# A change to a kernel

A Trainium2 kernel in raw Bass. Each change is traced through the code before it is run; then its result is given, and at the end why.

## The inputs

From the reference program:

~~~python
D_MODEL = 2048
BATCH = 1
SEQ = 256
DEPTH = 2
MEM_LEN = 256
MEM_HEADS = 4
MEM_HEAD_DIM = 128
MEM_WIDTH = MEM_HEADS * MEM_HEAD_DIM
MIX_WIDTH = D_MODEL - MEM_WIDTH
POOL_WINDOWS = (2, 4, 8, 16)
N_POOL_GROUPS = len(POOL_WINDOWS)
POOL_GROUP_DIM = MIX_WIDTH // N_POOL_GROUPS
DIFF_HEADS = 12
DIFF_QK_DIM = 64
DIFF_V_DIM = 2 * DIFF_QK_DIM
ROPE_DIM = DIFF_QK_DIM // 4
ROPE_THETA = 500000.0
Q_BLOCK = 128
D_FF = 5632
CONV_WIDTH = 3
LN_EPS = 1e-5
RMS_EPS = 1e-6
DEEPNORM_ALPHA = (2.0 * DEPTH) ** 0.25
DEEPNORM_BETA = (8.0 * DEPTH) ** -0.25
N_POOL_LAYERS = (DEPTH + 1) // 2
N_DIFF_LAYERS = DEPTH // 2
POOL_IN_WIDTH = MIX_WIDTH + MEM_WIDTH
DIFF_IN_WIDTH = 3 * MIX_WIDTH + MEM_WIDTH
kernel_name = 'hybrid_pool_diffattn_deepnorm'
~~~

The reference program's inputs, by name, type and shape:

~~~text
x: float32 [1, 256, 2048]
mem: float32 [1, 256, 2048]
positions: int32 [1, 256]
pool_w_in: float32 [1, 2048, 2048]
pool_w: float32 [1, 4, 384, 384]
pool_scale: float32 [1, 1536]
diff_w_in: float32 [1, 2048, 5120]
diff_lambda_q1: float32 [1, 64]
diff_lambda_k1: float32 [1, 64]
diff_lambda_q2: float32 [1, 64]
diff_lambda_k2: float32 [1, 64]
diff_subln_g: float32 [1, 128]
mem_w_kv: float32 [2, 2048, 1024]
w_out: float32 [2, 2048, 2048]
ln1_g: float32 [2, 2048]
ln1_b: float32 [2, 2048]
ffn_w_up: float32 [2, 2048, 11264]
ffn_conv_w: float32 [2, 3, 11264]
ffn_conv_b: float32 [2, 11264]
ffn_w_down: float32 [2, 5632, 2048]
ln2_g: float32 [2, 2048]
ln2_b: float32 [2, 2048]
~~~

## The kernel

This version passes the check below. Parts that the changes do not touch are left out, as marked.

~~~python
import math
from contextlib import ExitStack
import numpy as np
import concourse.bass as bass
from concourse import mybir
F32 = mybir.dt.float32
F32R = mybir.dt.float32r
I32 = mybir.dt.int32
ALU = mybir.AluOpType
ACT = mybir.ActivationFunctionType
AX = mybir.AxisListType
P = 128
DEPTH = 2
S = 256
TT = S // P
D = 2048
KT = D // P
MEM_HEADS = 4
MEM_W = 512
MIX = D - MEM_W
MIX_T = MIX // P
# ... lines 22 to 26 left out
QK = 64
ROPE_HALF = 8
ROPE_THETA = 500000.0
D_FF = 5632
FF_T = D_FF // P
CHUNK = 512
PIECE = 4
SLOTS = 4
# ... lines 35 to 41 stand in the diff
LAM_INIT = 0.8 - 0.6 * math.exp(-0.3 * 1)
RSQRT_MAGIC, RSQRT_STEP, RSQRT_CENTRE = 1595932665.0, 0.703952253, 2.38924456
MASKED = -1e30
PAD = max(WINDOWS)
CONV_COLS = 2 * FF_T
LN_COL = 4 * CONV_COLS
SCALE_COL = LN_COL + 4 * KT
TABLE = SCALE_COL + MIX_T
POOL_ORDER = (3, 2, 1, 0)
# ... lines 51 to 53 left out
OUT_PIECES = ((3, 2, 1, 0), (3, 0, 1, 2))
# ... lines 55 to 57 left out
QK_PAIRS = [(w, half) for w in DIFF_ORDER if w == 9 or w < 6 for half in range(2)]
# ... lines 59 to 64 left out
MEM_PARTS = ((0, 1), (1, 2), (2, 4), (4, 6), (6, 8), (8, 12), (12, 16))
# ... lines 66 to 74 left out
class Stream:
    def __init__(self, before, chunks, pieces, width=CHUNK):
        self.chunks, self.pieces, self.width = chunks, pieces, width
        self.first = before.first + before.chunks * before.pieces if before else 0
# ... lines 79 to 82 left out
    def granule(self, c, k, j):
        return c * (self.pieces * PIECE) + ((self.first + k) * PIECE + j)
# ... lines 85 to 90 left out
    def split_at(self, k, j):
        return (self.half0 + k) % HALVES * PIECE + j
# ... lines 93 to 97 left out
    def used(self, c):
        return self.granule(c, self.pieces, 0)
class Order:
    def __init__(self, eng, sem):
        self.eng, self.sem, self.count, self.steps = eng, sem, 0, 0
    def then(self, ins):
        ins.then_inc(self.sem, 1)
        self.count = self.count + 1
        self.steps += 1
    def wait(self):
        self.eng.wait_ge(self.sem, self.count)
    def done(self, ins):
        self.then(ins)
        self.wait()
def build(nc, a):
    ctx = ExitStack()
    def sb(name, shape, dt=F32, stack=ctx):
        return stack.enter_context(nc.sbuf_tensor(name, shape, dt))
    def sem(name):
        return ctx.enter_context(nc.semaphore(name))
    raw = sb("raw", [P, SLOTS, PIECE * CHUNK])
    w_hi = sb("w_hi", [P, HALVES * PIECE, CHUNK], F32R)
    w_lo = sb("w_lo", [P, HALVES * PIECE, CHUNK], F32R)
    x_tok = sb("x_tok", [P, TT, D])
    conv = sb("conv", [P, 2, 2, 512])
    gb = sb("gb", [P, 2, CHUNK])
    table = sb("table", [P, DEPTH, TABLE])
    ident = sb("ident", [P, P])
# ... lines 126 to 133 stand in the diff
    rs_u = sb("rs_u", [P, TT, HEADS])
# ... lines 135 to 141 stand in the diff
    subln = sb("subln", [P, 1])
    steps16 = sb("steps16", [P, PAD], I32)
    pool_fix = sb("pool_fix", [P, len(WINDOWS), PAD])
    pos_i = sb("pos_i", [P, TT], I32)
    trig = sb("trig", [P, 7, TT, ROPE_HALF])
    def region(name, parts):
        stack = ExitStack()
        made = [sb(f"{name}_{n}", shape, dt, stack) for n, shape, dt in parts]
        stack.close()
        return made
    split_x = ("xT", [P, KT, 2, S], F32R)
    xT, act = region("ffn", [split_x, ("act", [P, FF_T, 2, S], F32R)])
    _, kvbuf, qmT0, memT, mem_raw, x_raw = region("memory", [
        split_x, ("kv", [P, 8, 512], F32), ("qmT", [P, MEM_HEADS, S], F32), ("memT", [P, KT, 2, S], F32R),
        ("mem", [P, KT, S], F32), ("x", [P, KT, S], F32)])
    _, _, _, dT, pool_h, pool_a, pool_b, probs0 = region("pool", [
        split_x, ("kv", [P, 8, 512], F32), ("qmT", [P, MEM_HEADS, S], F32), ("dT", [P, MIX_T, 2, S], F32R),
        ("h", [P, 4, PAD + S], F32), ("a", [P, 4, PAD + S], F32), ("b", [P, 4, PAD + S], F32),
        ("probs", [P, 2, TT, S], F32)])
    _, h_tok, qkT, qmT1, kv1, probs1, scores, square, rot = region("diff", [
# ... lines 162 to 173 stand in the diff
        return acc[:, bass.ds(b, 1), lo:hi].rearrange("p a n -> p (a n)")
    def two(ap):
        return ap.rearrange("p (k s) -> p k s", k=2)
    def stage_place(b):
        return conv[:, b // 2 % 2, b % 2, :]
    s_kv = Stream(None, 4, 4)
    s_pool_in = Stream(s_kv, 4, 4)
    s_pool_w = Stream(s_pool_in, 1, 3, MIX // 4)
    s_out0 = Stream(s_pool_w, 4, 4)
    s_up0 = Stream(s_out0, 2 * FF_CHUNKS, 4)
    s_down0 = Stream(s_up0, 4, FF_T // PIECE)
    s_diff = Stream(s_down0, DIFF_W // CHUNK, 4)
# ... lines 186 to 191 stand in the diff
    hi_made = sem("hi_made")
    lo_made = sem("lo_made")
    granule_used = sem("granule_used")
# ... lines 195 to 204 left out
    out_gb_loaded = sem("out_gb_loaded")
    stages = ["x", "mem", "ln1_0", "ln2_0", "ln1_1", "pool_mix", "diff_mix", "mem_o0", "mem_o1"]
    banked = {s: sem(f"{s}_banked") for s in stages}
# ... lines 208 to 214 stand in the diff
    mem_probs = [sem(f"mem_probs{l}") for l in range(2)]
    mem_pT = [sem(f"mem_pT{l}") for l in range(2)]
    mem_pT_copied = [sem(f"mem_pT_copied{l}") for l in range(2)]
# ... lines 218 to 224 stand in the diff
    silu_made = [sem(f"silu_made{l}") for l in range(2)]
    product_made = [sem(f"product_made{l}") for l in range(2)]
# ... lines 227 to 231 left out
    rotated, qk_banked, qk_copied = sem("rotated"), sem("qk_banked"), sem("qk_copied")
    scored, shifted, exped, mixed = sem("scored"), sem("shifted"), sem("exped"), sem("mixed")
# ... lines 234 to 240 stand in the diff
        def load_piece(st, c, k, w, col, piece=None):
            free = st.slot_split(c, k)
            if not (isinstance(free, int) and free <= 0):
                sp.wait_ge(lo_made, free)
            r = (k if piece is None else piece) * PIECE * P
            src = w[r:r + PIECE * P, bass.ds(col, st.width)].rearrange("(j p) n -> p j n", p=P)
            dst = raw[:, k % SLOTS, :].rearrange("p (j n) -> p j n", n=CHUNK)[:, :, 0:st.width]
            sp.dma_start(dst, src).then_inc(piece_loaded[k % SLOTS], 16)
        def load_chunk(st, c, w, col, pieces=None):
            for k in range(st.pieces):
                load_piece(st, c, k, w, col, pieces[k] if pieces else None)
        def load_rows(l, n, n_ln, c):
            sp.wait_ge(gb_free, 4 * n_ln + 1 + c)
            for i, name in enumerate((f"ln{n + 1}_g", f"ln{n + 1}_b")):
                sp.dma_start(gb[:, i, :], a[name][l:l + 1, bass.ds(c * CHUNK, CHUNK)].broadcast_to([P, CHUNK])).then_inc(gb_loaded, 16)
        def load_mem(i):
            lo, hi = MEM_PARTS[i]
# ... lines 258 to 273 left out
        for i, name in enumerate(("diff_lambda_q1", "diff_lambda_q2", "diff_lambda_k1", "diff_lambda_k2")):
            sp.dma_start(lam_in[:, i, :], a[name][0:1, :].broadcast_to([P, QK])).then_inc(small_loaded, 16)
        sp.dma_start(subln[:, :], a["diff_subln_g"].rearrange("a p -> p a")).then_inc(small_loaded, 16)
        for t in range(TT):
            sp.dma_start(pos_i[:, t:t + 1], a["positions"][0:1, t * P:(t + 1) * P].rearrange("a p -> p a")).then_inc(small_loaded, 16)
        for c in range(2, 4):
            load_chunk(s_kv, c, a["mem_w_kv"][1], (c - 2) * CHUNK)
        sp.dma_start(x_tok[:, :, :], a["x"][0].rearrange("(t p) n -> p t n", p=P)).then_inc(x_tok_loaded, 16)
        for c in range(4):
            load_chunk(s_pool_in, c, a["pool_w_in"][0], POOL_ORDER[c] * CHUNK)
            if c == 1:
                sp.wait_ge(kv_evacuated, 4)
                sp.dma_start(kv1_dram[:, :, :], kvbuf[:, 4:8, :]).then_inc(kv1_stored, 16)
        load_chunk(s_pool_w, 0, a["pool_w"][0].rearrange("g r n -> (g r) n"), 0, POOL_W_PIECES)
        for l in range(DEPTH):
            if l == 1:
# ... lines 290 to 297 stand in the diff
                        sp.dma_start(kv1[:, :, :], kv1_dram[:, :, :]).then_inc(kv1_loaded, 16)
            for c in range(4):
                load_chunk(s_out[l], c, a["w_out"][l], c * CHUNK, OUT_PIECES[l])
# ... lines 301 to 309 left out
            if l == 1:
                sp.wait_ge(granule_used, s_up[1].used(2 * FF_CHUNKS - 1))
                for i, name in enumerate(("ln2_g", "ln2_b")):
                    sp.dma_start(out_gb[:, i, :], a[name][1:2, :].broadcast_to([P, D])).then_inc(out_gb_loaded, 16)
# ... lines 314 to 324 stand in the diff
        nc.gpsimd.memset(mask[:, :], 0.0).then_inc(zeroed, 1)
        pool.wait_ge(zeroed, 2)
        nc.gpsimd.affine_select(out=ident[:, :], in_=ident[:, :], compare_op=ALU.not_equal, fill=1.0,
                                base=0, pattern=[[-1, P]], channel_multiplier=1).then_inc(ident_made, 1)
        nc.gpsimd.affine_select(out=mask[:, :], in_=mask[:, :], compare_op=ALU.is_ge, fill=MASKED,
                                base=0, pattern=[[-1, P]], channel_multiplier=1).then_inc(ident_made, 1)
        nc.gpsimd.iota(steps16[:, :], pattern=[[1, PAD]], base=1, channel_multiplier=0).then_inc(steps_made, 1)
# ... lines 332 to 387 stand in the diff
                hi_granule(st, 0, i // PIECE, i % PIECE)
                if i % 2 == 1 and i < KT - 2:
                    split_bank((i + 1) // 2)
        def mem_exp(l, h):
# ... lines 392 to 395 left out
            for t in range(TT):
                i = (h % 2) * TT + t
                ins = nc.scalar.activation(probs[l][:, h % 2, t, :], acc[:, 4 + h % 2, t * S:(t + 1) * S], ACT.Exp,
                                           bias=mx[:, i:i + 1], scale=float(P) ** -0.5, accum_out=sums[:, i:i + 1])
# ... lines 400 to 418 left out
        def taps(l, s, g):
# ... lines 420 to 426 left out
            for b in range(2):
                for f in range(2):
                    col = g * 4 + (s * FF_T + 2 * b + f)
                    ins = nc.scalar.activation(conv[:, s, b, f * S:(f + 1) * S], acc[:, 2 * s + b, f * S:(f + 1) * S],
                                               ACT.Identity, bias=table[:, l, bass.ds(col + 3 * CONV_COLS, 1)],
                                               scale=table[:, l, bass.ds(col + 2 * CONV_COLS, 1)])
# ... lines 433 to 517 left out
        for l in range(DEPTH):
# ... lines 519 to 525 left out
            else:
# ... lines 527 to 539 left out
                def head_exp(h):
# ... lines 541 to 543 left out
                    for t in range(TT):
                        for m in range(2):
                            i = 2 * t + m
                            keys = slice(t * P, t * P + (t + 1) * P)
                            ins = nc.scalar.activation(scores[:, t, m, 0:(t + 1) * P], acc[:, 4 + m, keys], ACT.Exp,
                                                       bias=mx[:, i:i + 1], accum_out=sums[:, i:i + 1])
# ... lines 550 to 618 left out
            last = FF_CHUNKS - 1
# ... lines 620 to 622 left out
            for b in range(2):
                for j in range(PIECE):
                    hi_granule(s_down[l], 0, 2 + b, j)
                    if j == 1:
# ... lines 627 to 639 stand in the diff
        def loop(start, end, per, body):
            before, steps = order.count, order.steps
            with nc.vector.Fori(start, end) as i:
                order.count = before + (i - start) * per
                body(i)
                assert order.steps - steps == per, (order.steps - steps, per)
# ... lines 646 to 654 stand in the diff
        def scale_bank(stage, b, src, gain, bias=None, filled=None):
            if filled is not None:
                dve.wait_ge(granule_used, filled)
            else:
                dve.wait_ge(banked[stage], b + 1)
            if b >= 4:
                dve.wait_ge(split[stage], b - 3)
# ... lines 662 to 664 left out
            ins.then_inc(scaled[stage], 1)
        def split_lo(stage, b, dst, kt0, src):
            dve.wait_ge(hi_split[stage], b + 1)
            nc.vector.tensor_tensor(dst[:, kt0:kt0 + 2, 1, :], two(src), dst[:, kt0:kt0 + 2, 0, :].bitcast(F32),
                                    ALU.subtract).then_inc(split[stage], 1)
        def rsqrt(of):
            v, y, t, u = of(rs_v), of(rs_y), of(rs_t), of(rs_u)
            order.done(nc.vector.tensor_scalar(y.bitcast(I32), v.bitcast(I32), -0.5, RSQRT_MAGIC, ALU.mult, ALU.add))
            order.done(nc.vector.tensor_tensor(t, y, y, ALU.mult))
            order.done(nc.vector.scalar_tensor_tensor(t, t, -RSQRT_STEP, v, ALU.mult, ALU.mult))
            order.done(nc.vector.scalar_tensor_tensor(y, t, RSQRT_STEP * RSQRT_CENTRE, y, ALU.add, ALU.mult))
            order.done(nc.vector.tensor_tensor(t, y, y, ALU.mult))
            order.done(nc.vector.tensor_tensor(t, t, v, ALU.mult))
            order.done(nc.vector.tensor_scalar(u, t, 0.375, -1.25, ALU.mult, ALU.add))
            order.done(nc.vector.tensor_tensor(u, u, t, ALU.mult))
            order.done(nc.vector.scalar_tensor_tensor(y, u, 1.875, y, ALU.add, ALU.mult))
        def resid_out(st, c):
            dve.wait_ge(granule_used, st.used(c))
            for t in range(TT):
# ... lines 684 to 738 stand in the diff
                if i % 2 == 1 and i < KT - 2:
                    lo((i + 1) // 2)
        def resid_affine(l, n, n_ln, c, i):
            x = x_tok[:, :, bass.ds(c * CHUNK, CHUNK)]
            row = gb[:, i:i + 1, :].broadcast_to([P, TT, CHUNK])
            if i == 0:
                dve.wait_ge(banked[f"ln{n + 1}_{l}"], KT // 2)
                dve.wait_ge(gb_loaded, 128 * n_ln + 32 + 32 * c)
                order.then(nc.vector.tensor_tensor(x, x, row, ALU.mult))
            else:
                order.wait()
                nc.vector.tensor_tensor(x, x, row, ALU.add).then_inc(gb_free, 1)
# ... lines 751 to 775 left out
        def conv_bank(l, s, b, g):
            dve.wait_ge(tap_now[l][s], g * 2 + (b + 1))
            for lag in (1, 2):
                for f in range(2):
                    col = g * 4 + (s * FF_T + 2 * b + f + (2 - lag) * CONV_COLS)
                    to = conv[:, s, b, f * S + lag:(f + 1) * S]
                    ins = nc.vector.scalar_tensor_tensor(to, acc[:, 2 * s + b, f * S:(f + 1) * S - lag],
# ... lines 783 to 805 left out
        pos_f, ang, turn, part = trig[:, 6, :, 0:1], trig[:, 4, :, :], trig[:, 5, :, :], trig[:, 6, :, :]
# ... lines 807 to 865 left out
        def pool_step(f, n, g, i):
# ... lines 867 to 877 left out
            if i == doublings + 1:
                ins = nc.vector.scalar_tensor_tensor(pool_h[:, fs, PAD:PAD + S], src[:, fs, PAD:PAD + S], 1.0 / WINDOWS[g],
# ... lines 880 to 935 left out
        for l in range(DEPTH):
# ... lines 937 to 952 left out
            else:
# ... lines 954 to 979 left out
                def head_mix(h):
# ... lines 981 to 986 left out
                    for t in range(TT):
                        keys = slice(0, (t + 1) * P)
                        ins = nc.vector.scalar_tensor_tensor(scores[:, t, 0, keys], scores[:, t, 1, keys], fold[:, t:t + 1],
                                                             scores[:, t, 0, keys], ALU.mult, ALU.add)
                    ins.then_inc(mixed, 1)
                def norm_heads(h0):
                    dve.wait_ge(squared, 2 * (h0 + 4))
                    def of(x):
# ... lines 995 to 998 left out
                    for t in range(TT):
                        o = h_tok[:, t, h0 * P:(h0 + 4) * P].rearrange("p (h n) -> p h n", n=P)
                        r = rs_y[:, t, h0:h0 + 4].rearrange("p (h a) -> p h a", a=1).broadcast_to([P, 4, P])
                        ins = nc.vector.tensor_tensor(o, o, r, ALU.mult)
# ... lines 1003 to 1030 left out
                for n in range(40, 44):
                    for j in range(PIECE):
                        lo_granule(s_out[1], 0, n - 40, j)
# ... lines 1034 to 1040 stand in the diff
                conv_bank(l, 1, 0, g - 1)
                lo_granule(s_up[l], 2 * g, 1, 0)
# ... lines 1043 to 1069 left out
            last = FF_CHUNKS - 1
# ... lines 1071 to 1076 left out
            product(l, 1, last)
            act_lo_part(l, 0, last)
            lo_piece(s_down[l], 0, 3)
            act_lo_part(l, 1, last)
# ... lines 1081 to 1109 stand in the diff
            pe.matmul(out, w[0], x[0], start=start, stop=False, skip_group_check=True)
            pe.matmul(out, w[0], x[1], start=False, stop=False, skip_group_check=True)
# ... lines 1112 to 1132 stand in the diff
                for j in range(PIECE):
                    features_granule(st, c, k, j, src, bank0)
        def tokens_chunk(st, c, src, bank0, pieces=None, ready=None):
            for k in range(st.pieces):
                for j in range(PIECE):
# ... lines 1138 to 1181 stand in the diff
            for h in range(MEM_HEADS):
                if (n, j) == (first + h, 0):
# ... lines 1184 to 1215 left out
        for _ in range(8):
# ... lines 1217 to 1246 left out
        for k in range(3):
            pe.wait_ge(dT_made, k + 1)
            if k == 1:
                pe.wait_ge(pool_evacuated, 3)
# ... lines 1251 to 1264 stand in the diff
        for l in range(DEPTH):
            if l == 0:
                for k in range(4):
                    for j in range(PIECE):
                        if k == 0 and j == 0:
                            pe.wait_ge(split["mem_o0"], 2)
                        if k > 0 and j == 0:
                            pe.wait_ge(split["pool_mix"], 2 * k)
                        tokens_granule(s_out[0], 0, k, j, xT, 0, OUT_PIECES[0][k])
                pe.wait_ge(split["pool_mix"], MIX_T // 2)
            else:
# ... lines 1276 to 1290 left out
                def beside(n, j):
# ... lines 1292 to 1335 left out
                    for i in range(len(QK_PAIRS)):
                        if (n, j) == (QK_SLOT[i], 3):
                            w, half = QK_PAIRS[i]
# ... lines 1339 to 1348 left out
                for n in range(40):
                    c, k = n // 4, n % 4
                    if c >= 2 and k == 0:
                        pe.wait_ge(h_evacuated, c - 1)
                    for j in range(PIECE):
# ... lines 1354 to 1359 stand in the diff
                    piece = OUT_PIECES[1][n - 40]
                    for j in range(PIECE):
                        beside(n, j)
                        if piece == 3 and j == 0:
                            pe.wait_ge(split["mem_o1"], 2)
                        if piece < 3 and j % 2 == 0:
                            pe.wait_ge(split["diff_mix"], 2 * piece + j // 2 + 1)
# ... lines 1367 to 1377 stand in the diff
                for s in range(2):
                    pe.wait_ge(conv_made[l][s], g * 2)
                    features_chunk(up, g * 2 + s, xT, 2 * s)
# ... lines 1381 to 1387 stand in the diff
        "ffn_w_down", "ln2_g", "ln2_b"]
# ... lines 1389 to 1407 left out
~~~

## The check

Each version is built for the chip and then run in the instruction-level simulator with its race detector on. The run must end, and the outputs must be finite and agree with the reference within bounds. A version can fail by a data race, a semaphore race, a deadlock, NaN or inf, wrong values, a read of memory that it has not written, or a refusal by the build. The simulator fills memory that was never written with NaN and refuses most reads of bytes that still belong to an earlier tile.

## Change 1, to the kernel above

~~~diff
--- before.py
+++ after.py
@@ -35,7 +35,10 @@
 HALVES = 2
 FF_CHUNKS = D_FF // CHUNK
 DIFF_W = 3 * MIX + MEM_W
-OUT_PARTS = (slice(0, 1024), slice(1024, 1536), slice(1536, D))
+HALF = CHUNK // 2
+LAST_BANK = (6, 7, 3)
+HEAD_BANK = 2
+OUT_PARTS = ((0, slice(0, 1024)), (0, slice(1024, D))) + tuple((1, slice(q * CHUNK, (q + 1) * CHUNK)) for q in range(4))
 ALPHA = (2.0 * DEPTH) ** 0.25
 LN_EPS = 1e-5
 RMS_EPS = 1e-6
@@ -126,8 +129,9 @@
     mask = sb("mask", [P, P])
     ident_r = sb("ident_r", [P, P], F32R)
     mask_r = sb("mask_r", [P, P], F32R)
-    stats = sb("stats", [P, TT, 4, 6])
+    stats = sb("stats", [P, TT, 8, 6])
     mean_var = sb("mean_var", [P, TT, 2])
+    rs1 = sb("rs1", [P, TT, 4])
     rs_v = sb("rs_v", [P, TT, HEADS])
     rs_y = sb("rs_y", [P, TT, HEADS])
     rs_t = sb("rs_t", [P, TT, HEADS])
@@ -135,7 +139,6 @@
     mx = sb("mx", [P, 16])
     sums = sb("sums", [P, 16])
     recip = sb("recip", [P, HEADS, TT, 2])
-    shift = sb("shift", [P, TT, 1])
     fold = sb("fold", [P, TT])
     lam_in = sb("lam_in", [P, 4, QK])
     lam = sb("lam", [P, 4])
@@ -162,12 +165,23 @@
         split_x, ("h_tok", [P, TT, DIFF_W], F32), ("qkT", [P, HEADS, 2 * S], F32), ("qmT", [P, MEM_HEADS, S], F32),
         ("kv", [P, 4, 512], F32), ("probs", [P, 2, TT, S], F32),
         ("scores", [P, TT, 2, S], F32), ("square", [P, 2 * TT, P], F32), ("rot", [P, 4, 128], F32)])
-    (out_gb,) = region("last", [("gb", [P, 2, D], F32)])
+    held_split = [(f"w_{x}", [P, PIECE, CHUNK], F32R) for x in ("hi", "lo")]
+    _, _, up_hi, up_lo = region("up_head", [split_x, ("act", [P, FF_T - 2 * PIECE, 2, S], F32R)] + held_split)
+    _, diff_hi, diff_lo = region("diff_head", [split_x] + held_split)
+    out_gb, last_hi, last_lo = region("last", [("gb", [P, 2, D], F32)] + held_split)
     acc = ctx.enter_context(nc.psum_tensor("acc", [P, 8, 512], F32))
     kv1_dram = nc.dram_tensor("kv1_dram", [P, 4, 512], F32, kind="Internal").ap()
     qmT = (qmT0, qmT1)
     probs = (probs0, probs1)
     kv = (kvbuf, kv1)
+    def split_place(st, c, k, j):
+        if st in split_head and isinstance(c, int) and (c, k) == (0, 0):
+            hi, lo = split_head[st]
+            return hi[:, j, :], lo[:, j, :]
+        if st is s_down1 and isinstance(c, int) and (c, k) == (3, st.pieces - 1):
+            return last_hi[:, j, :], last_lo[:, j, :]
+        at = st.split_at(k, j)
+        return w_hi[:, at, 0:st.width], w_lo[:, at, 0:st.width]
     def bank(b, lo, hi):
         if isinstance(b, int):
             return acc[:, b, lo:hi]
@@ -186,6 +200,7 @@
     s_out1 = Stream(s_diff, 4, 4)
     s_up1 = Stream(s_out1, 2 * FF_CHUNKS, 4)
     s_down1 = Stream(s_up1, 4, FF_T // PIECE)
+    split_head = {s_up0: (up_hi, up_lo), s_up1: (up_hi, up_lo), s_diff: (diff_hi, diff_lo)}
     s_out, s_up, s_down = (s_out0, s_out1), (s_up0, s_up1), (s_down0, s_down1)
     granule_loaded = [sem(f"granule_loaded{i}") for i in range(SINGLES)]
     piece_loaded = [sem(f"piece_loaded{s}") for s in range(SLOTS)]
@@ -208,7 +223,7 @@
     scaled = {s: sem(f"{s}_scaled") for s in stages}
     hi_split = {s: sem(f"{s}_hi_split") for s in stages}
     split = {s: sem(f"{s}_split") for s in stages}
-    head_scaled, head_hi, head_made = sem("head_scaled"), sem("head_hi"), sem("head_made")
+    head_banked, head_hi, head_made = sem("head_banked"), sem("head_hi"), sem("head_made")
     mem_scored = [sem(f"mem_scored{l}") for l in range(2)]
     mem_shifted = [sem(f"mem_shifted{l}") for l in range(2)]
     mem_exped = [sem(f"mem_exped{l}") for l in range(2)]
@@ -218,7 +233,7 @@
     mem_o_made = [sem(f"mem_o_made{l}") for l in range(2)]
     mem_o_copied = [sem(f"mem_o_copied{l}") for l in range(2)]
     z_made = [[sem(f"z_made{l}{n}") for n in range(2)] for l in range(2)]
-    tokens0_summed = sem("tokens0_summed")
+    tokens0_summed, tokens1_half = sem("tokens0_summed"), sem("tokens1_half")
     gb_loaded, gb_free = sem("gb_loaded"), sem("gb_free")
     tap_now = [[sem(f"tap_now{l}{s}") for s in range(2)] for l in range(2)]
     conv_made = [[sem(f"conv_made{l}{s}") for s in range(2)] for l in range(2)]
@@ -234,7 +249,6 @@
     att_T, att_copied, o_made, squared = sem("att_T"), sem("att_copied"), sem("o_made"), sem("squared")
     o_normed = sem("o_normed")
     out_made, out_stored = sem("out_made"), sem("out_stored")
-    shift_made, tail_normed, tail_gained, tail_made = sem("shift_made"), sem("tail_normed"), sem("tail_gained"), sem("tail_made")
     block = ctx.enter_context(nc.Block())
     @block.sync
     def _(sp):
@@ -290,8 +304,8 @@
                 for c in range(DIFF_W // CHUNK):
                     for k in range(4):
                         load_piece(s_diff, c, k, a["diff_w_in"][0], DIFF_ORDER[c] * CHUNK, OUT_PIECES[1][k] if c == DIFF_LAST else None)
-                        if k == 2 and c < 4:
-                            load_rows(0, 1, 1, c)
+                        if k == 3 and 0 < c < 5:
+                            load_rows(0, 1, 1, c - 1)
                     if c == 0:
                         sp.wait_ge(kv1_stored, 16)
                         sp.wait_ge(granule_used, s_down[0].used(3))
@@ -314,11 +328,10 @@
             with nc.sync.Fori(1, 4) as c:
                 load_chunk(s_down[l], c, a["ffn_w_down"][l], c * CHUNK)
         out_rows = a["out"][0].rearrange("(t p) n -> p t n", p=P)
-        for made, n, t, part in ((out_made, 1, 0, 0), (tail_made, 1, 0, 2), (out_made, 2, 1, 0), (out_made, 3, 0, 1),
-                                 (tail_made, 2, 1, 2), (out_made, 4, 1, 1)):
-            sp.wait_ge(made, n)
-            sp.dma_start(out_rows[:, t, OUT_PARTS[part]], x_tok[:, t, OUT_PARTS[part]]).then_inc(out_stored, 16)
-        sp.wait_ge(out_stored, 16 * 6)
+        for n, (t, cols) in enumerate(OUT_PARTS):
+            sp.wait_ge(out_made, n + 1)
+            sp.dma_start(out_rows[:, t, cols], x_tok[:, t, cols]).then_inc(out_stored, 16)
+        sp.wait_ge(out_stored, 16 * len(OUT_PARTS))
     @block.gpsimd
     def _(pool):
         nc.gpsimd.memset(ident[:, :], 0.0).then_inc(zeroed, 1)
@@ -332,56 +345,48 @@
         nc.gpsimd.memset(gb[:, :, :], 0.0).then_inc(gb_free, 1)
         pool.wait_ge(granule_used, s_kv.used(3))
         nc.gpsimd.memset(pool_h[:, :, 0:PAD], 0.0).then_inc(pads_made, 1)
-        pool.wait_ge(out_gb_loaded, 32)
-        for t in range(TT):
-            cols = x_tok[:, t, OUT_PARTS[2]]
-            pool.wait_ge(tail_normed, t + 1)
-            nc.gpsimd.tensor_tensor(cols, cols, out_gb[:, 0, OUT_PARTS[2]], ALU.mult).then_inc(tail_gained, 1)
-            pool.wait_ge(tail_gained, t + 1)
-            nc.gpsimd.tensor_tensor(cols, cols, out_gb[:, 1, OUT_PARTS[2]], ALU.add).then_inc(tail_made, 1)
     @block.scalar
     def _(act_e):
         def hi_granule(st, c, k, j):
             if j == 0:
                 act_e.wait_ge(piece_loaded[k % SLOTS], st.loaded(c, k))
+            hi, _ = split_place(st, c, k, j)
             free = st.split_free(c, k, j)
+            if st in split_head and isinstance(c, int) and (c, k) == (0, 0):
+                free = s_down0.granule(3, 2, 0) if st is s_diff else s_out[0 if st is s_up0 else 1].used(0)
             if not (isinstance(free, int) and free <= 0):
                 act_e.wait_ge(granule_used, free)
-            nc.scalar.activation(w_hi[:, st.split_at(k, j), 0:st.width], raw[:, k % SLOTS, j * CHUNK:j * CHUNK + st.width],
+            nc.scalar.activation(hi, raw[:, k % SLOTS, j * CHUNK:j * CHUNK + st.width],
                                  ACT.Copy).then_inc(hi_made, 1)
         def hi_piece(st, c, k):
             for j in range(PIECE):
                 hi_granule(st, c, k, j)
-        def split_hi(stage, b, dst, kt0, src):
+        def split_hi(stage, b, dst, kt0, src, before=0):
             if src == "staged":
-                act_e.wait_ge(scaled[stage], b + 1)
+                act_e.wait_ge(scaled[stage], b + 1 - before)
                 src = stage_place(b)
             else:
                 act_e.wait_ge(banked[stage], b + 1)
             nc.scalar.activation(dst[:, kt0:kt0 + 2, 0, :], two(src), ACT.Copy).then_inc(hi_split[stage], 1)
         def first_chunk(st, l, n):
             stage = f"ln{n + 1}_{l}"
-            def affine(b, f):
+            def affine(b, f, to):
                 gain = LN_COL + 2 * n * KT + 2 * b + f
-                return nc.scalar.activation(stage_place(b)[:, f * S:(f + 1) * S], acc[:, 4 + b % 4, f * S:(f + 1) * S], ACT.Identity,
+                return nc.scalar.activation(to, acc[:, 4 + b % 4, f * S:(f + 1) * S], ACT.Identity,
                                             bias=table[:, l, gain + KT:gain + KT + 1], scale=table[:, l, gain:gain + 1])
             def split_bank(b):
                 act_e.wait_ge(banked[stage], b + 1)
                 if b >= 4:
                     act_e.wait_ge(split[stage], b - 3)
-                affine(b, 0)
-                affine(b, 1).then_inc(scaled[stage], 1)
-                split_hi(stage, b, xT, 2 * b, "staged")
+                affine(b, 0, stage_place(b)[:, 0:S])
+                affine(b, 1, stage_place(b)[:, S:2 * S]).then_inc(scaled[stage], 1)
+                split_hi(stage, b, xT, 2 * b, "staged", before=1)
             hi_piece(st, 0, 0)
             if (l, n) == (0, 0):
                 act_e.wait_ge(table_loaded, 16)
             act_e.wait_ge(banked[stage], 1)
-            affine(0, 0).then_inc(head_scaled, 1)
-            affine(0, 1).then_inc(scaled[stage], 1)
-            act_e.wait_ge(head_scaled, 2 * l + n + 1)
-            nc.scalar.activation(xT[:, 0, 0, :], stage_place(0)[:, 0:S], ACT.Copy).then_inc(head_hi, 1)
-            act_e.wait_ge(scaled[stage], 1)
-            nc.scalar.activation(xT[:, 1, 0, :], stage_place(0)[:, S:2 * S], ACT.Copy).then_inc(hi_split[stage], 1)
+            affine(0, 0, xT[:, 0, 0, :]).then_inc(head_hi, 1)
+            affine(0, 1, xT[:, 1, 0, :]).then_inc(hi_split[stage], 1)
             split_bank(1)
             split_bank(2)
             for i in range(PIECE, KT):
@@ -627,13 +632,12 @@
                         act_hi_part(l, b, last)
             for k in range(4, FF_T // PIECE):
                 hi_piece(s_down[l], 0, k)
-            with nc.scalar.Fori(1, 4) as c:
+            with nc.scalar.Fori(1, 4 - l) as c:
                 for k in range(FF_T // PIECE):
                     hi_piece(s_down[l], c, k)
-        act_e.wait_ge(shift_made, 1)
-        for t in range(TT):
-            cols = x_tok[:, t, OUT_PARTS[2]]
-            nc.scalar.activation(cols, cols, ACT.Identity, bias=shift[:, t, :], scale=rs_y[:, t, 0:1]).then_inc(tail_normed, 1)
+            if l == 1:
+                for k in range(FF_T // PIECE):
+                    hi_piece(s_down[1], 3, k)
     @block.vector
     def _(dve):
         order = Order(dve, dve_order)
@@ -646,9 +650,8 @@
             order.count = before + (end - start) * per
         def lo_granule(st, c, k, j):
             dve.wait_ge(hi_made, st.granule(c, k, j) + 1)
-            at = st.split_at(k, j)
-            nc.vector.tensor_tensor(w_lo[:, at, 0:st.width], raw[:, k % SLOTS, j * CHUNK:j * CHUNK + st.width],
-                                    w_hi[:, at, 0:st.width].bitcast(F32), ALU.subtract).then_inc(lo_made, 1)
+            hi, lo = split_place(st, c, k, j)
+            nc.vector.tensor_tensor(lo, raw[:, k % SLOTS, j * CHUNK:j * CHUNK + st.width], hi.bitcast(F32), ALU.subtract).then_inc(lo_made, 1)
         def lo_piece(st, c, k):
             for j in range(PIECE):
                 lo_granule(st, c, k, j)
@@ -684,55 +687,78 @@
                 cols = x_tok[:, t, bass.ds(c * CHUNK, CHUNK)]
                 order.then(nc.vector.scalar_tensor_tensor(cols, cols, ALPHA, bank(2 * c + t, 0, CHUNK), ALU.mult, ALU.add))
             order.wait()
-            for t in range(TT):
-                order.then(nc.vector.bn_stats(stats[:, t, bass.ds(c, 1), :].rearrange("p a n -> p (a n)"), x_tok[:, t, bass.ds(c * CHUNK, CHUNK)]))
+            def row(t, at):
+                return stats[:, t, bass.ds(at, 1), :].rearrange("p a n -> p (a n)")
+            order.then(nc.vector.bn_stats(row(0, c), x_tok[:, 0, bass.ds(c * CHUNK, CHUNK)]))
+            for half in range(2):
+                order.then(nc.vector.bn_stats(row(1, c * 2 + half), x_tok[:, 1, bass.ds(c * CHUNK + half * HALF, HALF)]))
         def proj_chunk(st, c):
             lo_piece(st, c, 0)
             resid_out(st, c - 1)
             for k in range(1, st.pieces):
                 lo_piece(st, c, k)
-        def resid_tile(st, t, n_norm):
-            if t == 0:
-                dve.wait_ge(tokens0_summed, n_norm)
+        def resid_tokens0(n_ln):
+            dve.wait_ge(tokens0_summed, n_ln + 1)
+            cols = x_tok[:, 0, 3 * CHUNK:D]
+            order.done(nc.vector.scalar_tensor_tensor(cols, cols, ALPHA, acc[:, LAST_BANK[0], :], ALU.mult, ALU.add))
+            order.done(nc.vector.bn_stats(stats[:, 0, 3, :], cols))
+            order.done(nc.vector.bn_aggr(mean_var[:, 0, :], stats[:, 0, 0:4, :]))
+        def resid_tokens1(st, half, n_ln):
+            if half == 0:
+                dve.wait_ge(tokens1_half, n_ln + 1)
             else:
                 dve.wait_ge(granule_used, st.used(3))
-            cols = x_tok[:, t, 3 * CHUNK:D]
-            order.done(nc.vector.scalar_tensor_tensor(cols, cols, ALPHA, acc[:, 6 + t, :], ALU.mult, ALU.add))
-            order.done(nc.vector.bn_stats(stats[:, t, 3, :], cols))
-            order.then(nc.vector.bn_aggr(mean_var[:, t, :], stats[:, t, :, :]))
-        def norm_stats():
-            order.wait()
-            order.done(nc.vector.tensor_scalar(rs_v[:, :, 0:1], mean_var[:, :, 1:2], LN_EPS, None, ALU.add))
-            rsqrt(lambda x: x[:, :, 0:1])
+            cols = x_tok[:, 1, 3 * CHUNK + half * HALF:3 * CHUNK + (half + 1) * HALF]
+            order.done(nc.vector.scalar_tensor_tensor(cols, cols, ALPHA, acc[:, LAST_BANK[1 + half], 0:HALF], ALU.mult, ALU.add))
+            order.done(nc.vector.bn_stats(stats[:, 1, 6 + half, :], cols))
+            if half == 1:
+                order.done(nc.vector.bn_aggr(mean_var[:, 1, :], stats[:, 1, :, :]))
+        def norm_rsqrt(t):
+            v, y, u, q = (rs1[:, t, i:i + 1] for i in range(4))
+            step2 = RSQRT_STEP * RSQRT_STEP
+            order.done(nc.vector.tensor_scalar(v, mean_var[:, t, 1:2], LN_EPS, None, ALU.add))
+            order.done(nc.vector.tensor_scalar(y.bitcast(I32), v.bitcast(I32), -0.5, RSQRT_MAGIC, ALU.mult, ALU.add))
+            order.done(nc.vector.tensor_scalar(u, y, y, v, ALU.mult, ALU.mult))
+            order.done(nc.vector.scalar_tensor_tensor(y, u, -RSQRT_CENTRE, y, ALU.add, ALU.mult))
+            order.done(nc.vector.tensor_scalar(u, y, y, v, ALU.mult, ALU.mult))
+            order.done(nc.vector.tensor_scalar(q, u, 0.375 * step2 * step2, -1.25 * step2, ALU.mult, ALU.add))
+            order.done(nc.vector.tensor_scalar(q, q, u, 1.875, ALU.mult, ALU.add))
+            order.done(nc.vector.scalar_tensor_tensor(y, q, -RSQRT_STEP, y, ALU.mult, ALU.mult))
         def norm_chunk(l, n, st, nxt):
-            stage = f"ln{n + 1}_{l}"
-            for j in range(2):
-                lo_granule(nxt, 0, 0, j)
-            resid_tile(st, 0, 2 * l + n + 1)
-            for j in range(2, PIECE):
-                lo_granule(nxt, 0, 0, j)
-            resid_tile(st, 1, 2 * l + n + 1)
-            norm_stats()
-            def z(q, t, part=slice(0, CHUNK)):
-                cols = x_tok[:, t, q * CHUNK + part.start:q * CHUNK + part.stop]
-                nc.vector.tensor_scalar(cols, cols, mean_var[:, t, 0:1], rs_y[:, t, 0:1],
-                                        ALU.subtract, ALU.mult).then_inc(z_made[l][n], 1)
+            stage, n_ln = f"ln{n + 1}_{l}", 2 * l + n
+            def z(t, lo, hi):
+                cols = x_tok[:, t, lo:hi]
+                nc.vector.tensor_scalar(cols, cols, mean_var[:, t, 0:1], rs1[:, t, 1:2], ALU.subtract, ALU.mult).then_inc(z_made[l][n], 1)
             def lo(b):
                 split_lo(stage, b, xT, 2 * b, stage_place(b))
-            for part in (slice(0, 2 * P), slice(2 * P, CHUNK)):
-                for t in range(TT):
-                    z(0, t, part)
-            z(1, 0)
-            z(1, 1)
-            dve.wait_ge(head_hi, 2 * l + n + 1)
-            nc.vector.tensor_tensor(xT[:, 0, 1, :], stage_place(0)[:, 0:S], xT[:, 0, 0, :].bitcast(F32), ALU.subtract).then_inc(head_made, 1)
-            dve.wait_ge(hi_split[stage], 1)
-            nc.vector.tensor_tensor(xT[:, 1, 1, :], stage_place(0)[:, S:2 * S], xT[:, 1, 0, :].bitcast(F32), ALU.subtract).then_inc(split[stage], 1)
-            z(2, 0)
-            z(2, 1)
+            def head(f):
+                to, gain = stage_place(0)[:, f * S:(f + 1) * S], LN_COL + 2 * n * KT + f
+                dve.wait_ge(head_banked, n_ln + 1)
+                order.done(nc.vector.tensor_scalar(to, acc[:, HEAD_BANK, f * S:(f + 1) * S], table[:, l, gain:gain + 1],
+                                                   table[:, l, gain + KT:gain + KT + 1], ALU.mult, ALU.add))
+                if f == 0:
+                    dve.wait_ge(head_hi, n_ln + 1)
+                else:
+                    dve.wait_ge(hi_split[stage], 1)
+                return nc.vector.tensor_tensor(xT[:, f, 1, :], to, xT[:, f, 0, :].bitcast(F32), ALU.subtract)
+            for j in range(PIECE):
+                lo_granule(nxt, 0, 0, j)
+            resid_tokens0(n_ln)
+            norm_rsqrt(0)
+            z(0, 0, 2 * P)
+            z(0, 2 * P, 4 * P)
+            z(0, CHUNK, 2 * CHUNK)
+            resid_tokens1(st, 0, n_ln)
+            resid_tokens1(st, 1, n_ln)
+            norm_rsqrt(1)
+            z(1, 0, 2 * P)
+            z(1, 2 * P, 4 * P)
+            head(0).then_inc(head_made, 1)
+            head(1).then_inc(split[stage], 1)
+            z(1, CHUNK, 2 * CHUNK)
             lo(1)
-            z(3, 0)
-            z(3, 1)
+            z(0, 2 * CHUNK, D)
+            z(1, 2 * CHUNK, D)
             lo(2)
             for i in range(PIECE, KT):
                 lo_granule(nxt, 0, i // PIECE, i % PIECE)
@@ -1034,7 +1060,7 @@
                         beside(n, j)
             if l > 0:
                 dve.wait_ge(gb_free, 8 + 1)
-            loop(1, 4, 4, lambda c: proj_chunk(s_out[l], c))
+            loop(1, 4, 5, lambda c: proj_chunk(s_out[l], c))
             norm_chunk(l, 0, s_out[l], s_up[l])
             def ffn_gate(g, resid):
                 lo_piece(s_up[l], 2 * g, 0)
@@ -1081,29 +1107,34 @@
             for k in range(4, FF_T // PIECE):
                 lo_piece(s_down[l], 0, k)
             dve.wait_ge(gb_free, 8 * l + 4 + 1)
-            loop(1, 4, 4, lambda c: proj_chunk(s_down[l], c))
+            loop(1, 4 - l, 5, lambda c: proj_chunk(s_down[l], c))
+            if l == 1:
+                proj_chunk(s_down[1], 3)
         def centred(t, cs):
             cols = x_tok[:, t, cs]
             order.then(nc.vector.scalar_tensor_tensor(cols, cols, mean_var[:, t, 0:1], out_gb[:, 0, cs], ALU.subtract, ALU.mult))
         def scaled_out(t, cs):
             cols = x_tok[:, t, cs]
-            nc.vector.scalar_tensor_tensor(cols, cols, rs_y[:, t, 0:1], out_gb[:, 1, cs], ALU.mult, ALU.add).then_inc(out_made, 1)
-        resid_tile(s_down[1], 0, 4)
+            nc.vector.scalar_tensor_tensor(cols, cols, rs1[:, t, 1:2], out_gb[:, 1, cs], ALU.mult, ALU.add).then_inc(out_made, 1)
+        last_ln = 2 * DEPTH - 1
+        parts = [[cs for t, cs in OUT_PARTS if t == of] for of in range(TT)]
+        resid_tokens0(last_ln)
         dve.wait_ge(out_gb_loaded, 32)
+        norm_rsqrt(0)
+        for cs in parts[0]:
+            centred(0, cs)
         order.wait()
-        centred(0, OUT_PARTS[0])
-        resid_tile(s_down[1], 1, 4)
-        norm_stats()
-        nc.vector.scalar_tensor_tensor(shift[:, :, :], mean_var[:, :, 0:1], -1.0, rs_y[:, :, 0:1], ALU.mult, ALU.mult).then_inc(shift_made, 1)
-        scaled_out(0, OUT_PARTS[0])
-        centred(1, OUT_PARTS[0])
-        centred(0, OUT_PARTS[1])
-        order.wait()
-        scaled_out(1, OUT_PARTS[0])
-        centred(1, OUT_PARTS[1])
-        scaled_out(0, OUT_PARTS[1])
-        order.wait()
-        scaled_out(1, OUT_PARTS[1])
+        for cs in parts[0]:
+            scaled_out(0, cs)
+        resid_tokens1(s_down[1], 0, last_ln)
+        resid_tokens1(s_down[1], 1, last_ln)
+        norm_rsqrt(1)
+        centred(1, parts[1][0])
+        for q, cs in enumerate(parts[1]):
+            order.wait()
+            if q < 3:
+                centred(1, parts[1][q + 1])
+            scaled_out(1, cs)
     @block.tensor
     def _(pe):
         def product3(out, w, x, start, stop):
@@ -1112,21 +1143,47 @@
             return pe.matmul(out, w[1], x[0], start=False, stop=stop, skip_group_check=True)
         def features_granule(st, c, k, j, src, bank0):
             kt = PIECE * k + j
-            at = st.split_at(k, j)
+            hi, lo = split_place(st, c, k, j)
             pe.wait_ge(lo_made, st.granule(c, k, j) + 1)
             for f in range(4):
                 fs = slice(f * P, (f + 1) * P)
-                ins = product3(bank(bank0 + f // 2, (f % 2) * S, (f % 2 + 1) * S), (w_hi[:, at, fs], w_lo[:, at, fs]),
+                ins = product3(bank(bank0 + f // 2, (f % 2) * S, (f % 2 + 1) * S), (hi[:, fs], lo[:, fs]),
                                (src[:, kt, 0, :], src[:, kt, 1, :]), kt == 0 and f % 2 == 0, kt == KT - 1)
+            ins.then_inc(granule_used, 1)
+        def features_head(st, n_ln):
+            hi, lo = split_place(st, 0, 0, 0)
+            pe.wait_ge(lo_made, st.granule(0, 0, 0) + 1)
+            pe.wait_ge(head_hi, n_ln + 1)
+            outs = [acc[:, f // 2, (f % 2) * S:(f % 2 + 1) * S] for f in range(4)]
+            for f in range(4):
+                fs = slice(f * P, (f + 1) * P)
+                pe.matmul(outs[f], hi[:, fs], xT[:, 0, 0, :], start=f % 2 == 0, stop=False, skip_group_check=True)
+                pe.matmul(outs[f], lo[:, fs], xT[:, 0, 0, :], start=False, stop=False, skip_group_check=True)
+            pe.wait_ge(head_made, n_ln + 1)
+            for f in range(4):
+                fs = slice(f * P, (f + 1) * P)
+                ins = pe.matmul(outs[f], hi[:, fs], xT[:, 0, 1, :], start=False, stop=False, skip_group_check=True)
             ins.then_inc(granule_used, 1)
         def tokens_granule(st, c, k, j, src, bank0, piece=None):
             kt = PIECE * (k if piece is None else piece) + j
-            at = st.split_at(k, j)
+            hi, lo = split_place(st, c, k, j)
             pe.wait_ge(lo_made, st.granule(c, k, j) + 1)
             for t in range(TT):
                 ts = slice(t * P, (t + 1) * P)
                 ins = product3(bank(bank0 + t, 0, CHUNK), (src[:, kt, 0, ts], src[:, kt, 1, ts]),
-                               (w_hi[:, at, :], w_lo[:, at, :]), (k, j) == (0, 0), (k, j) == (st.pieces - 1, PIECE - 1))
+                               (hi, lo), (k, j) == (0, 0), (k, j) == (st.pieces - 1, PIECE - 1))
+            ins.then_inc(granule_used, 1)
+        def tokens_head(st, n_ln):
+            hi, lo = split_place(st, 0, 0, 0)
+            pe.wait_ge(lo_made, st.granule(0, 0, 0) + 1)
+            pe.wait_ge(head_hi, n_ln + 1)
+            for t in range(TT):
+                ts = slice(t * P, (t + 1) * P)
+                pe.matmul(acc[:, t, :], xT[:, 0, 0, ts], hi, start=True, stop=False, skip_group_check=True)
+                pe.matmul(acc[:, t, :], xT[:, 0, 0, ts], lo, start=False, stop=False, skip_group_check=True)
+            pe.wait_ge(head_made, n_ln + 1)
+            for t in range(TT):
+                ins = pe.matmul(acc[:, t, :], xT[:, 0, 1, t * P:(t + 1) * P], hi, start=False, stop=False, skip_group_check=True)
             ins.then_inc(granule_used, 1)
         def features_chunk(st, c, src, bank0):
             for k in range(st.pieces):
@@ -1138,44 +1195,70 @@
                     if ready is not None and j % 2 == 0:
                         pe.wait_ge(ready, 2 * k + j // 2 + 1)
                     tokens_granule(st, c, k, j, src, bank0, pieces[k] if pieces else None)
-        def last_tokens_chunk(st, src, bank0, pieces=None, ready=None):
-            c, last = 3, st.pieces - 1
-            for k in range(last):
+        def last_tokens_chunk(st, src, pieces=None, ready=None, held=1):
+            c, first = 3, st.pieces - held
+            halves = (slice(0, HALF), slice(HALF, CHUNK))
+            def last_product(part, k, j):
+                t, cols = (0, slice(0, CHUNK)) if part == 0 else (1, halves[part - 1])
+                kt, ts = PIECE * (pieces[k] if pieces else k) + j, slice(t * P, (t + 1) * P)
+                hi, lo = split_place(st, c, k, j)
+                return product3(acc[:, LAST_BANK[part], 0:cols.stop - cols.start], (src[:, kt, 0, ts], src[:, kt, 1, ts]), (hi[:, cols], lo[:, cols]),
+                                (k, j) == (0, 0), (k, j) == (st.pieces - 1, PIECE - 1))
+            for k in range(first):
                 for j in range(PIECE):
                     if ready is not None and j % 2 == 0:
                         pe.wait_ge(ready, 2 * k + j // 2 + 1)
-                    tokens_granule(st, c, k, j, src, bank0, pieces[k] if pieces else None)
-            for t in range(TT):
-                ts = slice(t * P, (t + 1) * P)
-                for j in range(PIECE):
-                    kt = PIECE * (pieces[last] if pieces else last) + j
-                    at = st.split_at(last, j)
-                    pe.wait_ge(lo_made, st.granule(c, last, j) + 1)
-                    ins = product3(acc[:, bank0 + t, :], (src[:, kt, 0, ts], src[:, kt, 1, ts]), (w_hi[:, at, :], w_lo[:, at, :]),
-                                   False, j == PIECE - 1)
-                    if t == TT - 1:
-                        ins.then_inc(granule_used, 1)
-                    elif j == PIECE - 1:
-                        ins.then_inc(tokens0_summed, 1)
+                    pe.wait_ge(lo_made, st.granule(c, k, j) + 1)
+                    for part in range(3):
+                        ins = last_product(part, k, j)
+                    ins.then_inc(granule_used, 1)
+            granules = [(k, j) for k in range(first, st.pieces) for j in range(PIECE)]
+            for k, j in granules:
+                pe.wait_ge(lo_made, st.granule(c, k, j) + 1)
+                ins = last_product(0, k, j)
+            ins.then_inc(tokens0_summed, 1)
+            for k, j in granules[:-2]:
+                last_product(1, k, j)
+                last_product(2, k, j).then_inc(granule_used, 1)
+            for k, j in granules[-2:]:
+                ins = last_product(1, k, j)
+            ins.then_inc(tokens1_half, 1)
+            for k, j in granules[-2:]:
+                last_product(2, k, j).then_inc(granule_used, 1)
+        def transpose_tokens(t, to, src, kt):
+            for f in range(2):
+                ins = pe.transpose(acc[:, to, f * S + t * P:f * S + (t + 1) * P], src[:, t, (kt + f) * P:(kt + f + 1) * P], ident[:, :])
+            return ins
         def transpose_bank(stage, i, b, src, kt):
             for f in range(2):
                 for t in range(TT):
                     ins = pe.transpose(acc[:, b, f * S + t * P:f * S + (t + 1) * P], src[:, t, (kt + f) * P:(kt + f + 1) * P], ident[:, :])
             ins.then_inc(banked[stage], 1)
         def normed_ahead(l, n, kt):
-            stage, i = f"ln{n + 1}_{l}", kt // 2
+            stage, i, z = f"ln{n + 1}_{l}", kt // 2, z_made[l][n]
             if kt == 0:
-                banks = (0, 1, 2)
-            else:
-                banks = (i + 2,) if kt % 2 == 0 and i + 2 < KT // 2 else ()
-            for b in banks:
-                pe.wait_ge(z_made[l][n], 2 * b + 2 if b < 2 else 2 * (b // 2) + 4)
-                if b >= 4:
-                    pe.wait_ge(split[stage], b - 3)
-                transpose_bank(stage, b, 4 + b % 4, x_tok, 2 * b)
-            if kt == 0:
-                pe.wait_ge(head_made, 2 * l + n + 1)
-            elif kt == 1 or kt % 2 == 0:
+                for t in range(TT):
+                    pe.wait_ge(z, 3 * t + 1)
+                    ins = transpose_tokens(t, 4, x_tok, 0)
+                    if t == 1:
+                        ins.then_inc(banked[stage], 1)
+                    ins = transpose_tokens(t, HEAD_BANK, x_tok, 0)
+                    if t == 1:
+                        ins.then_inc(head_banked, 1)
+                    pe.wait_ge(z, 3 * t + 2)
+                    ins = transpose_tokens(t, 5, x_tok, 2)
+                    if t == 1:
+                        ins.then_inc(banked[stage], 1)
+                return
+            if kt == 1:
+                pe.wait_ge(split[stage], 1)
+            if kt % 2 == 0:
+                for b in (2, 3) if kt == 2 else (i + 2,):
+                    if b < KT // 2:
+                        pe.wait_ge(z, 6 if b < 4 else 8)
+                        if b >= 4:
+                            pe.wait_ge(split[stage], b - 3)
+                        transpose_bank(stage, b, 4 + b % 4, x_tok, 2 * b)
                 pe.wait_ge(split[stage], i + 1)
         def mem_beside(l, n, j, first):
             q, kvb, pr = qmT[l], kv[l], probs[l]
@@ -1251,14 +1334,14 @@
             for j in range(PIECE):
                 kt = PIECE * POOL_W_PIECES[k] + j
                 g = kt // GROUP_T
-                at = s_pool_w.split_at(k, j)
+                hi, lo = split_place(s_pool_w, 0, k, j)
                 pe.wait_ge(lo_made, s_pool_w.granule(0, k, j) + 1)
                 first, last = (PIECE * k + j == end for end in POOL_ENDS[g])
                 for f in range(GROUP_T):
                     ft = GROUP_T * g + f
                     fs = slice(f * P, (f + 1) * P)
                     b = POOL_BANK[ft // 2]
-                    ins = product3(acc[:, b, (ft % 2) * S:(ft % 2 + 1) * S], (w_hi[:, at, fs], w_lo[:, at, fs]),
+                    ins = product3(acc[:, b, (ft % 2) * S:(ft % 2 + 1) * S], (hi[:, fs], lo[:, fs]),
                                    (dT[:, kt, 0, :], dT[:, kt, 1, :]), first and b not in started, last)
                     started.add(b)
                 ins.then_inc(granule_used, 1)
@@ -1354,6 +1437,9 @@
                         if c == 0:
                             normed_ahead(0, 1, PIECE * k + j)
                         beside(n, j)
+                        if n == j == 0:
+                            tokens_head(s_diff, 1)
+                            continue
                         tokens_granule(s_diff, c, k, j, xT, 2 * (c % 2), OUT_PIECES[1][k] if c == DIFF_LAST else None)
                 pe.wait_ge(scaled["diff_mix"], 2)
                 for n in range(40, 44):
@@ -1367,11 +1453,14 @@
                         tokens_granule(s_out[1], 0, n - 40, j, xT, 0, piece)
             with nc.tensor.Fori(1, 3) as c:
                 tokens_chunk(s_out[l], c, xT, c * 2, OUT_PIECES[l])
-            last_tokens_chunk(s_out[l], xT, 6, OUT_PIECES[l])
+            last_tokens_chunk(s_out[l], xT, OUT_PIECES[l], held=2)
             up = s_up[l]
             for k in range(4):
                 for j in range(PIECE):
                     normed_ahead(l, 0, PIECE * k + j)
+                    if k == j == 0:
+                        features_head(up, 2 * l)
+                        continue
                     features_granule(up, 0, k, j, xT, 0)
             features_chunk(up, 1, xT, 2)
             with nc.tensor.Fori(1, FF_CHUNKS) as g:
@@ -1381,7 +1470,7 @@
             pe.wait_ge(conv_made[l][0], 2 * FF_CHUNKS)
             with nc.tensor.Fori(0, 3) as c:
                 tokens_chunk(s_down[l], c, act, c * 2, ready=act_made[l])
-            last_tokens_chunk(s_down[l], act, 6)
+            last_tokens_chunk(s_down[l], act, held=2 + l)
     ctx.close()
 _INS = ["table", "x", "x_T", "mem_T", "positions", "pool_w_in", "pool_w", "diff_w_in", "diff_lambda_q1", "diff_lambda_k1",
         "diff_lambda_q2", "diff_lambda_k2", "diff_subln_g", "mem_w_kv", "w_out", "ln1_g", "ln1_b", "ffn_w_up",
~~~

### Trace

1. Hunks, in order.
- Constants: `HALF`, `LAST_BANK = (6, 7, 3)`, `HEAD_BANK = 2`, a new `OUT_PARTS` of six (token tile, columns) pairs.
- Buffers: `stats` goes to 8 rows, `rs1` is new, `shift` is gone. Regions `up_head`, `diff_head` and an extended `last` hold extra split buffers, chosen by `split_place`.
- Semaphores: `head_banked` and `tokens1_half` are new. `head_scaled`, `shift_made` and the `tail_*` family are gone.
- SP: `load_rows` moves to `k == 3 and 0 < c < 5`, and the output stores are reworked.
- Pool: the tail block is removed.
- ACT: `hi_granule` uses `split_place` and overrides `free` for heads. For bank 0, `affine` writes xT directly. `s_down1` chunk 3 is unrolled.
- DVE: residual per half, `norm_rsqrt` per token tile, a new `norm_chunk`, a new ending.
- PE: `features_head`, `tokens_head`, a three-part `last_tokens_chunk` with `held`, a new `normed_ahead`.

2. Does bank 3 collide in the last projection chunk? Chunk 1 filled banks 2 and 3. DVE reads them in `resid_out(st, 1)`, inside `proj_chunk(st, 2)`, with `order.wait()`, before it makes lo of (3,0,0). PE waits `lo_made` for (3,0,0) before writing bank 3. Later, `tokens1_half` lets DVE read bank 7 while PE's remaining products of the chunk write only bank 3, and bank 3 is read after `granule_used` reaches `st.used(3)`. Bank 6 is read after `tokens0_summed`, with PE on 7 and 3. Those accesses stay apart.

3. z counts: token tile 0 gives 1, 2, 3; token tile 1 gives 4, 5, 6; the wide ones give 7 and 8. PE waits 1, 2, 4, 5 for transposes of columns 0 to 511, then 6 for b = 2 and 3 (columns 512 to 1023), then 8. Each wait covers its columns. The head copy in bank 2 is read by DVE after `head_banked`. The next writer of bank 2 comes after PE waits `split[stage]` at 1, which `head(1)` increments, so this order holds.

4. ACT staging: `scaled` is now first incremented by bank 1, and the wait is `b + 1 - before` = b, so b = 1 waits for 1. The count fits. ACT writes `stage_place(4)` only after `split[stage]` is 1, which follows both DVE head reads. Norm indices 0, 1 and 2 match `features_head(up, 2 * l)` and `tokens_head(s_diff, 1)`.

5. Arithmetic in `norm_rsqrt`: y' = (u − C)·y is the old y divided by −STEP. With u = y'²v, the old t is STEP²·u, so q = 0.375·STEP⁴·u − 1.25·STEP², then q·u + 1.875, then times −STEP·y'. That equals the old result. `tensor_scalar` with `y, v` takes two [P,1] scalars of one dtype, which the Trainium skill's VectorE page requires. Steps per `resid_out` are 2 + 1 + 2 = 5, as `loop(..., 5, ...)` asserts. Token tile 1's eight statistics rows each cover 256 columns, and token tile 0 uses four of 512.

6. Region bytes. `up_hi` begins at 32 + 36·2 = 104 KiB and `up_lo` ends at 120 KiB, which equals the diff region's 32+40+24+4+8+4+4+2+2 = 120 KiB. It overlies kv1, probs1, scores, square and rot. ACT waits `s_out[..].used(0)`, after PE has consumed the mixed results. Act tiles 36 to 43 are written only near the last gate chunks. `diff_hi` and `diff_lo` occupy act tiles 0 to 7, and the wait `s_down0.granule(3, 2, 0)` means pieces 0 and 1 of chunk 3 are consumed. PE runs all three parts for k < 9 there, so tiles 0 to 7 are finished.

7. `load_rows` for row c now follows piece (c+1, 3), whose raw slot needs lo of (c, 3). The DVE lines calling `resid_affine` during diff are left out, so their place cannot be checked. Nothing printed shows a cycle there.

8. How many split buffers does `held` need? `w_hi` has `HALVES * PIECE` = 8 granules, two pieces. `split_at(k, j)` is `(half0 + k) % 2 * 4 + j`, so pieces 8 and 10 share a half. For `s_out` (4 pieces) and `s_down0` (11 pieces) `held=2` keeps the last two pieces in different halves. In `s_down0`, hi of (3,10,j) needs (3,8,j) used, and piece 8 is in the `range(first)` loop with first = 9, so PE increments `granule_used` there. That case flows.

9. For layer 1, `last_tokens_chunk(s_down[l], act, held=2 + l)` gives held = 3, first = 8. Pieces 8, 9 and 10 are all held. `split_place` puts (3,10) in `last_hi`/`last_lo`, a third place, so bytes are not short. Does ACT's wait follow that move?

10. `hi_granule` computes `free = st.split_free(c, k, j)` and replaces it only under `if st in split_head and ... (c, k) == (0, 0)`. `split_head` has `s_up0`, `s_up1` and `s_diff`, not `s_down1`. So (3,10,j) keeps the ordinary value. The body of `split_free` is left out, but its minimum is fixed by use: it is the only wait in `hi_granule` guarding ACT's overwrite of a `w_hi` half against PE's reads. Before the change (3,10,j) overwrote the slot of (3,8,j), and the passing kernel needed at least `granule(3, 8, j) + 1`. The class is not altered by the diff.

11. Trace the end. PE finishes k = 0..7 of chunk 3, so `granule_used` stands at `granule(3, 8, 0)`. It then enters
`for k, j in granules: pe.wait_ge(lo_made, st.granule(c, k, j) + 1); ins = last_product(0, k, j)`
with no increment of `granule_used` inside. It does pieces 8 and 9, then waits for lo of (3,10,0).

12. DVE's `lo_granule` for (3,10,0) waits `hi_made` at `granule(3, 10, 0) + 1`. ACT makes that only after `act_e.wait_ge(granule_used, free)` with free at least `granule(3, 8, 0) + 1`. The first increment past `granule(3, 8, 0)` is `last_product(2, k, j).then_inc(granule_used, 1)`, behind PE's blocked wait in the same in-order stream. PE waits for DVE, DVE for ACT, ACT for PE. No other instruction increments `granule_used` for this granule.

13. Other places. The removed Pool block goes with all its waits. `OUT_PARTS` has six entries and `scaled_out` is called 2 + 4 times, matching `out_made` up to 6. `last_hi` and `last_lo` at 16 to 32 KiB lie in xT bytes, idle after the up projection.

14. Weighing: banks, counts, arithmetic and overlays close on printed lines, apart from the unseen `resid_affine` calls. The three-engine cycle in steps 11 and 12 holds on every schedule and comes in the last chunk of layer 1's down projection. The forecast is a hang there.

Verdict before the run: it deadlocks (chance of passing: 6 in 100).

### Result

The version deadlocked.

~~~text
DeadlockException: Deadlock detected!
simulate(): machine quiescent with 51 timeline(s) still parked — deadlock:
  core 0 I-15894: parked on SemWait { wait: SyncWait { sync_type: semaphore, id: 113, ant_name: Some("lo_made"), wait_mode: sem_ge_imm, wait_value: Some(1481), wait_reg: None }, receive_overhead_ns: 29 }
  core 0 I-159
~~~

## Trying a fix

Steps 10 to 12 found it: `granule(3, 10, 0)` of `s_down1` is 1480, so the message's `lo_made` wait for 1481 is step 11's PE wait; the second timeline is cut off. The repair supplies the wait that `last_hi` and `last_lo` need: the end of xT's reads.

~~~diff
--- before.py
+++ after.py
@@ -355,4 +355,6 @@
             if st in split_head and isinstance(c, int) and (c, k) == (0, 0):
                 free = s_down0.granule(3, 2, 0) if st is s_diff else s_out[0 if st is s_up0 else 1].used(0)
+            if st is s_down1 and isinstance(c, int) and (c, k) == (3, st.pieces - 1):
+                free = s_up1.used(2 * FF_CHUNKS - 1)
             if not (isinstance(free, int) and free <= 0):
                 act_e.wait_ge(granule_used, free)
~~~

ACT now waits for 1308 uses, while PE stands at 1472, so hi and lo of the last piece are made and PE goes on. Pieces 8 and 9 keep their halves, and the xT bytes have no reader after 1308. The final normalisation and the six stores run for the first time; their counts agree on printed lines, which leaves a modest risk of a hidden fault. Chance of passing: 88 in 100.

The patched version passed the check.

The run confirms that piece 10 of the last chunk can be made while PE holds pieces 8 to 10, and that the new ending finishes within bounds; the patched version was not run on a chip. The patch cures the fault: it gives up no part of the change and keeps a guard on the overlaid xT bytes. No printed line shows another place to mend. The change's other hunks were not run alone.

## Why change 1 failed

Before it makes a result, a producer may not wait for an increment that the consumer issues only after the consumer's own wait for that same result. The rule comes from the code's in-order waits. Before the change only piece 10 was held back, and PE incremented `granule_used` for piece 8 in the ordinary loop. The failing kernel would also hang on a chip, since the cycle is in the waits themselves (not run).

The trace in hindsight. The forecast was right, by the real cause. Steps 9 to 12 decided it, and they hold. The runs support step 10, which inferred the least value of the unprinted `split_free`: replacing that value alone, for this one piece, ended the hang. Step 7 rested on left-out `resid_affine` calls. The first message already rules out a hang there: PE had come to the wait for 1481, in chunk 3 of `s_down1`, whose pieces SP loads after every `load_rows` of the diff projection. The patched version keeps the same `load_rows` order and ends.

To carry over. When a change moves a piece to a buffer of its own so that the consumer can hold more pieces before signalling, check that the producer's free-slot wait moved with it, by comparing its value with the count reached when the hold begins.
